# A change to a kernel

A Trainium2 kernel in Tile. Each change is traced through the code before it is run; then its result is given, and at the end why.

## The inputs

From the reference program:

~~~python
D_MODEL = 1024
BATCH = 1
SEQ = 256
DEPTH = 2
MIX_A = D_MODEL // 2
RET_HEADS = 4
RET_HEAD_DIM = (D_MODEL - MIX_A) // RET_HEADS
RET_WIDTH = RET_HEADS * RET_HEAD_DIM
IN_COLS = 2 * MIX_A + 4 * RET_WIDTH
CONV_WIDTH = 31
RET_CHUNK = 128
ROPE_BASE = 10000.0
S5_GROUP = 16
S5_GROUPS = D_MODEL // S5_GROUP
S5_STATE = 64
D_FF = 4 * D_MODEL
N_EVEN = (DEPTH + 1) // 2
N_ODD = DEPTH // 2
EPS = 1e-6
DEPTH_2 = 1
MEM_LEN = 256
GLA_HEADS = 4
GLA_DK = 64
GLA_DV = 128
GLA_RANK = 16
GLA_TAU = 16.0
GLA_CHUNK = 64
GLA_QK = GLA_HEADS * GLA_DK
GLA_V = GLA_HEADS * GLA_DV
FOX_HEADS = 4
FOX_HD = 128
FOX_W = FOX_HEADS * FOX_HD
FOX_BLOCK = 128
MEM_HEADS = 4
MEM_HD = 128
MEM_W = MEM_HEADS * MEM_HD
N_BRANCH = 3
BRANCH_W = 512
D_FF_2 = -(-8 * D_MODEL // (3 * 256)) * 256
IN_SIZES = (GLA_QK, GLA_QK, GLA_V, GLA_V, GLA_RANK,
            FOX_W, FOX_W, FOX_W, FOX_HEADS,
            MEM_W,
            N_BRANCH * D_MODEL)
IN_WIDTH = sum(IN_SIZES)
def setup_inputs(seed=0):
    out = dict(first_inputs(seed))
    for name, value in second_inputs(seed + 1).items():
        if name != "x":
            out[name + "_2"] = value
    return out
def setup_inputs(seed=0):
    import zlib
    import numpy as np
    out = dict(_drawn_inputs(seed))
    spreads = {}
    factors = {'conv_b': 8.0,
     'cln_g': 5.587,
     'cln_b': 8.0,
     's5_lam_re': 64.0,
     'g_mix_2': 3.464,
     'b_gla_a_2': 3.838,
     'g_gla_out_2': 8.0,
     'b_fox_f_2': 5.384,
     'g_fox_q_2': 8.0,
     'g_fox_k_2': 23.315,
     'g_mem_2': 8.0,
     'g_mem_q_2': 8.0,
     'g_mem_k_2': 8.0,
     'b_gate_2': 2.913,
     'g_ffn_2': 11.907}
    for name, (base, spread) in spreads.items():
        noise = np.random.default_rng([zlib.crc32(name.encode()), seed]).standard_normal(out[name].shape)
        drawn = base * np.exp(spread * noise) if base else spread * noise
        out[name] = jnp.asarray(drawn.astype(out[name].dtype))
    for name, factor in factors.items():
        out[name] = (out[name] * factor).astype(out[name].dtype)
    return out
~~~

## The kernel

This version passes the check below. Parts that the changes do not touch are left out, as marked.

~~~python
import math
from contextlib import ExitStack, contextmanager
import numpy as np
import concourse.bass as bass
from concourse import mybir
F32 = mybir.dt.float32
F32R = mybir.dt.float32r
U8 = mybir.dt.uint8
I32 = mybir.dt.int32
AF = mybir.ActivationFunctionType
ALU = mybir.AluOpType
MT = bass.MemoryType
T = 256
EPS = 1e-6
# ... lines 15 to 23 left out
def layout(v):
# ... lines 25 to 30 stand in the diff
    fox = np.zeros((128, 1), np.float32)
    fox[32:36, 0] = f(v["b_fox_f_2"])[0]
    vec = [cols(v["norm_g"]), cols(v["ada_b"]), cols(v["conv_b"]), cols(v["cln_g"]), cols(v["cln_b"]), cols(v["s5_d"]),
           cols(v["norm_f"]), cols(v["g_mix_2"]), cols(v["g_gla_out_2"]), cols(v["b_gla_a_2"]), cols(v["g_fox_q_2"]),
           cols(v["g_fox_k_2"]), cols(v["g_mem_2"]), cols(v["g_mem_q_2"]), cols(v["g_mem_k_2"]), cols(v["b_gate_2"]),
           cols(v["g_ffn_2"]), fox, cols(v["c"]),
# ... lines 37 to 44 stand in the diff
    d["w_out"] = dense(f(v["w_out"])[0], 512)
# ... lines 46 to 65 stand in the diff
    bc = []
    for r in ("re", "im"):
        b = f(v["s5_b_" + r])[0].reshape(2, 4, 16, 64, 16)
# ... lines 69 to 76 left out
    half = 64
# ... lines 78 to 86 left out
    ident = np.eye(128)
# ... lines 88 to 97 left out
class Fill:
    def __init__(self, *gens):
        self.gens = list(gens)
# ... lines 101 to 113 left out
    def drain(self, left=0):
        while len(self.gens) > left:
            for _ in self.gens.pop(0):
# ... lines 117 to 142 stand in the diff
        self.n = 0
# ... lines 144 to 150 left out
        self.tsteps, self.tj = (0, 1, 2, 2, 2), (2, 2, 2, 2)
        self.sq_tags = ("q2",) * 4
# ... lines 153 to 156 left out
        self.s4 = 4
        self.rates = (1.25, 0.375, (0, 0, 0), 0.25, (0, 0))
# ... lines 159 to 170 left out
        self.pc_tag = self.pb_tag = "at"
# ... lines 172 to 176 left out
    def each(fn, args):
        for a in args:
            fn(*a)
            yield
# ... lines 181 to 204 left out
    def held_at(self, ends):
        bb = self.nc.cur_bb.bb
        info = mybir.DependencyInfo(mybir.DependencyClass.NoSync, mybir.DependencyReason.DATA)
        m = len(bb.instructions)
        yield
        for i in list(bb.instructions)[m:]:
            if i.engine in ends:
                self.tc.add_manual_dep(i, ends[i.engine], info)
    def pinned(self, fill):
# ... lines 214 to 217 left out
        fill.drain()
# ... lines 219 to 221 left out
    def behind(self, fill, n=None):
        DVE = mybir.EngineType.DVE
        self.after(fill, self.rate if n is None else n, DVE, self.last(DVE))
    def q(self, what):
        return getattr(self.nc, self.queue.get(what, "sync"))
    def name(self, p):
        self.n += 1
        return f"{p}{self.n}"
    def sb(self, shape, dt=F32, tag=None):
        n = int(np.prod(shape[1:])) * (1 if dt == U8 else 4)
        tag = tag or ("s8" if n > 4096 else "s4" if n > 2048 else "s2" if n > 1024 else "s1" if n > 256 else "s0")
        return self.pools[tag].tile(shape, dt, name=self.name(tag), tag=tag)
    def ps(self, tag="at"):
        return self.psum[tag].tile([128, 512], F32, name=self.name(tag), tag=tag)
    def keep(self, shape, name, dt=F32):
        return self.cpool.tile(shape, dt, name=name)
    def load(self, src, kn, n):
        w = self.wr.tile([128, 2048], F32, name=self.name("w"), tag="w")[:, :kn * n].rearrange("p (k n) -> p k n", n=n)
        self.nc.sync.dma_start(w, src)
        return w
    def split(self, w, kn, n):
        hi = self.wh.tile([128, 2048], F32R, name=self.name("hi"), tag="hi")[:, :kn * n].rearrange("p (k n) -> p k n", n=n)
        lo = self.wh.tile([128, 2048], F32R, name=self.name("lo"), tag="lo")[:, :kn * n].rearrange("p (k n) -> p k n", n=n)
        m = kn // self.nsplit if kn % self.nsplit == 0 else kn
        for k in range(0, kn, m):
            self.hilo(hi[:, k:k + m], lo[:, k:k + m], w[:, k:k + m])
        return hi, lo
    def piece(self, name, j, k0=0, kn=8, n=256):
        src = self.I[name][j][:, k0:k0 + kn, :]
        return self.split(self.load(src, kn, n), kn, n)
    def hilo(self, hi, lo, h):
        self.nc.scalar.activation(hi, h, AF.Copy)
        self.nc.vector.tensor_tensor(lo, h, hi.bitcast(F32), op=ALU.subtract)
    def mm3(self, ps, sh, sl, mh, ml, start, stop):
        mm = self.nc.tensor.matmul
        mm(ps, sh, mh, start=start, stop=False, skip_group_check=True)
        mm(ps, sh, ml, start=False, stop=False, skip_group_check=True)
        mm(ps, sl, mh, start=False, stop=stop, skip_group_check=True)
    def lin(self, ps, W, act, ks, start=True, stop=True, cols=(0, 1)):
        for n, (k, ka) in enumerate(ks):
            for ci, c in enumerate(cols):
# ... lines 263 to 274 stand in the diff
        ve.tensor_scalar(g.bitcast(I32), v.bitcast(I32), -0.5, 1597463007.0, op0=ALU.mult, op1=ALU.add)
        for n in range(3):
            ve.scalar_tensor_tensor(t, v, -0.5, g, op0=ALU.mult, op1=ALU.mult)
            ve.tensor_tensor(t, t, g, op=ALU.mult)
            o = out if n == 2 and out is not None else g
            ve.scalar_tensor_tensor(o, t, 1.5, g, op0=ALU.add, op1=ALU.mult)
        return o
    def rsqrt_eps(self, ms, out=None):
# ... lines 283 to 324 stand in the diff
        nc.sync.dma_start(self.vec, self.I["vec"])
        self.ident = self.keep([128, 128], "ident")
# ... lines 327 to 333 stand in the diff
        c = self.col("c", 0, 8)
        t = self.sb([128, 8])
        nc.scalar.activation(t, c, AF.Tanh, scale=0.5)
# ... lines 337 to 343 left out
        ps = self.ps("fa")[:, 0:256]
# ... lines 345 to 376 left out
    def modv(self, l, which):
        return self.mod[l][:, 8 * which:8 * which + 8]
    def modg(self, l, which, norm):
        g = self.keep([128, 8], self.name("modg"))
# ... lines 381 to 390 stand in the diff
        with ExitStack() as es:
            for t, b in bufs.items():
                self.pools[t] = es.enter_context(self.tc.tile_pool(name=self.name("phase"), bufs=b, reuse_waits="tile"))
            yield
        self.pools = old
    def pair(self, tag="mm"):
        return self.ps(tag).rearrange("p (c t) -> p c t", c=2)
    def mixer0(self, x, h, fill, need, after_conv, each):
        nc = self.nc
        piece = self.piece
        def step_piece(*a):
            self.np = getattr(self, "np", 0) + 1
            if self.np > self.nofill:
                fill.step(self.rate)
            return piece(*a)
        K8 = [(k, k) for k in range(8)]
# ... lines 407 to 418 left out
        acc = self.sb([128, 4, T])
# ... lines 420 to 441 left out
        for s in range(2):
            dst = self.sb([128, 4, T])
            for j in range(2):
# ... lines 445 to 452 left out
                nc.vector.tensor_tensor(dst[:, 2 * j:2 * j + 2], t1, t2, op=ALU.add)
# ... lines 454 to 463 stand in the diff
            G = self.sb([128, 2, 2, T])
            nc.sync.dma_start(G, self.I["const"][:, C_G + 1024 * j:C_G + 1024 * j + 1024].rearrange("p (h m t) -> p h m t", h=2, m=2))
            po = self.pair("at")
# ... lines 467 to 475 left out
            sq, o = self.sb([128, 2, T], tag="q2"), self.sb([128, 2, T])
# ... lines 477 to 480 left out
        for j in range(2):
# ... lines 482 to 488 left out
            pb = self.spread(ms[j]).rearrange("p (a t) -> p a t", a=2)
# ... lines 490 to 502 stand in the diff
        for ch in range(4):
            nc.tensor.matmul(mu, self.inv512, acc[:, ch], start=ch == 0, stop=ch == 3)
        xc = acc
# ... lines 506 to 510 left out
                sq = self.sb([128, 2, T], tag="q2")
# ... lines 512 to 520 left out
        for ch in range(4):
# ... lines 522 to 526 left out
            self.hilo(ah[:, ch], al[:, ch], t)
        need()
# ... lines 529 to 542 stand in the diff
            hid[q] = hh, hl
            for j in range(2):
                ps = self.pair()
                self.lin(ps, self.piece(f"fc1_{l}", 2 * q + j), h, K8)
                r = self.sb([128, 2, T])
                nc.scalar.activation(r, ps, AF.Relu)
                if (2 * q + j) % 4 in self.sq_act[l]:
                    nc.scalar.activation(r, r, AF.Square)
                else:
                    nc.vector.tensor_tensor(r, r, r, op=ALU.mult)
                self.hilo(hh[:, 2 * j:2 * j + 2], hl[:, 2 * j:2 * j + 2], r)
                self.behind(fill)
                if l == 0:
                    self.paced(self.tsteps[3] if q else self.tsteps[4])
# ... lines 557 to 570 stand in the diff
        fc1(0)
        for q in range(8):
            if q < 7:
                fc1(q + 1)
            fc2(q)
    def tiny(self, shape=(128, 64), dt=F32):
        self.nt = getattr(self, "nt", 0) + 1
        return self.prep.tile(list(shape), dt, name=f"tiny{self.nt}")
# ... lines 579 to 584 left out
        tt = eng.tensor_tensor
        tt(t[0], a[0], b[0], op=ALU.mult)
        tt(t[1], a[1], b[1], op=ALU.mult)
        tt(o[0], t[0], t[1], op=ALU.subtract)
        tt(t[0], a[0], b[1], op=ALU.mult)
        tt(t[1], a[1], b[0], op=ALU.mult)
        tt(o[1], t[0], t[1], op=ALU.add)
# ... lines 592 to 617 left out
        nc, I, v = self.nc, self.I, self.nc.vector
# ... lines 619 to 642 left out
        c2 = float(np.float32(2 * math.pi - c1))
# ... lines 644 to 658 left out
        den, f, nr = self.early("ea"), [self.early(), self.early()], self.early("eb")
# ... lines 660 to 665 left out
        v.tensor_tensor(n, nr, lr, op=ALU.mult)
# ... lines 667 to 670 left out
        v.tensor_tensor(a, nr, li, op=ALU.mult)
# ... lines 672 to 709 left out
        bufs = {"V": 2, "bc": 3}.get(tag, 1)
# ... lines 711 to 763 left out
            pk = self.ps("fp")
# ... lines 765 to 786 left out
                pt = self.ps("fp")
# ... lines 788 to 797 left out
    def paced(self, n):
        ET = mybir.EngineType
        bb = self.nc.cur_bb.bb
        info = mybir.DependencyInfo(mybir.DependencyClass.NoSync, mybir.DependencyReason.DATA)
        ends = {e: self.last(e) for e in self.pins}
        if self.pin_sp:
            ends[ET.SP] = self.last(ET.SP)
        m = len(bb.instructions)
        self.tables.step(n)
        for i in list(bb.instructions)[m:]:
            if i.engine in ends:
                self.tc.add_manual_dep(i, ends[i.engine], info)
    def s5(self, x, u, fill, need, between, each, l=1):
        nc, v = self.nc, self.nc.vector
        H2 = self.sb([128, 16, 8, 16])
        for ih in range(2):
# ... lines 814 to 833 left out
        Y = self.sb([128, 8, 16, 16])
# ... lines 835 to 856 left out
        tt = v.tensor_tensor
        mt = []
# ... lines 859 to 877 left out
            pX = self.ps("mm").rearrange("p (i r d q) -> p i r d q", i=2, r=2, d=2)
# ... lines 879 to 895 left out
            t = [self.sb([128, 2, 8, 32], tag="q2") for _ in range(2)]
# ... lines 897 to 922 left out
        def finish(ih):
# ... lines 924 to 926 left out
            for t2 in range(2):
                po = self.ps("mm").rearrange("p (t e j) -> p t e j", t=4, e=4)
                for t in range(4):
                    src = Y[:, 4 * t2 + t, 8 * ih:8 * ih + 8].rearrange("p i c -> p (i c)")
                    nc.tensor.transpose(po[:, t].rearrange("p e j -> p (e j)"), src, self.ident)
                for e in range(4):
                    ut = u[:, ih, 4 * t2:4 * t2 + 4, e]
# ... lines 934 to 940 stand in the diff
# ... lines 941 to 959 left out
        between()
# ... lines 961 to 998 stand in the diff
            ps = self.pair()
            self.lin(ps, self.piece(name, j), h, [(k, k) for k in range(8)])
            d = dst[:, 2 * n:2 * n + 2]
            sq = self.sb([128, 2, T], tag="q2")
# ... lines 1003 to 1016 left out
        ms = self.ps(self.pc_tag)[:, 0:4]
# ... lines 1018 to 1024 left out
        sq = self.sb([128, 2, T], tag="q2")
# ... lines 1026 to 1031 left out
        nc.scalar.activation(t, t, AF.Tanh, scale=0.5)
        nc.scalar.activation(t, t, AF.Ln, scale=0.5, bias=self.half[0:z.shape[0], 0:1])
        nc.vector.scalar_tensor_tensor(out, z, 0.0, t, op0=ALU.min, op1=ALU.add)
    def memory(self):
        nc = self.nc
# ... lines 1037 to 1044 stand in the diff
            nc.scalar.activation(hh[:, c], m[:, c], AF.Copy, scale=g[:, c:c + 1])
            nc.vector.scalar_tensor_tensor(hl[:, c], m[:, c], g[:, c:c + 1], hh[:, c].bitcast(F32), op0=ALU.mult, op1=ALU.subtract)
        yield
# ... lines 1048 to 1078 stand in the diff
        tt = v.tensor_tensor
        K8 = [(k, k) for k in range(8)]
        rb2 = rb[:, None, :].to_broadcast([128, 2, T])
# ... lines 1082 to 1109 left out
        fill = Fill(self.each(gate, [(i, j) for i in range(3) for j in range(4)]))
        ps = self.ps()[:, :T]
        W = self.piece("w_small", 0, n=128)
# ... lines 1113 to 1119 left out
        pa = self.pair("at")
# ... lines 1121 to 1131 left out
        nc.scalar.activation(en, cm, AF.Exp, scale=-1.0)
# ... lines 1133 to 1136 left out
        tt(er, ep, rb2, op=ALU.mult)
        tt(en, en, rb2, op=ALU.mult)
        tt(eo, eo, rb2, op=ALU.mult)
# ... lines 1140 to 1144 left out
        nc.scalar.copy(cq, pc[:, 0:8].rearrange("p (b h) -> p b h", b=2))
        ncum = self.sb([4, T])
# ... lines 1147 to 1153 stand in the diff
            self.lin(pg, self.piece("w_in2", 4 + c), h, K8)
# ... lines 1155 to 1159 left out
        ps = self.pair()
        self.lin(ps, self.piece("w_in2", 0), h, K8)
        v.scalar_tensor_tensor(qi, ps, 0.125, er, op0=ALU.mult, op1=ALU.mult)
        ps = self.pair()
        self.lin(ps, self.piece("w_in2", 1), h, K8)
        tt(ki, ps, en, op=ALU.mult)
        tt(ko, ps, eo, op=ALU.mult)
# ... lines 1167 to 1218 left out
        fq, fk, fv = self.sb([128, 4, T]), self.sb([128, 4, T]), self.sb([128, 2, 512])
        rq = self.keep([128, 8, 2], "rq")
        A = self.sb([128, 4, 384])
        for g in range(2):
# ... lines 1223 to 1225 left out
            for a in range(2):
                hd = 2 * g + a
                for b, (o, nk) in enumerate(((0, 128), (128, 256))):
# ... lines 1229 to 1235 stand in the diff
            L = self.sb([128, 2, T])[:, :].rearrange("p a t -> p (a t)")
            for b, (o, nk) in enumerate(((0, 128), (128, 256))):
# ... lines 1238 to 1260 left out
        mk, mv = self.mk, self.mv
# ... lines 1262 to 1291 left out
        fill.drain()
        self.mark("b2.branch")
        mh, ml = self.sb([128, 8, T], F32R, "h"), self.sb([128, 8, T], F32R, "h")
        for n, i in enumerate((0, 1, 2)):
            for j in range(2):
                W = self.piece("w_br", i * 2 + j, kn=4, n=512)
                for c2 in range(2):
# ... lines 1299 to 1302 left out
                    if n:
# ... lines 1304 to 1325 stand in the diff
            hid[q] = hh, hl
            for j in range(nj):
# ... lines 1328 to 1334 left out
                tt(t, t, pu, op=ALU.mult)
# ... lines 1336 to 1349 stand in the diff
                up(q + 1)
            down(q)
    def build(self, stop=None):
        nc = self.nc
        with ExitStack() as es:
# ... lines 1355 to 1357 left out
            self.psum = {t: pool("ps" + t, b, space=MT.PSUM) for t, b in (("mm", 2), ("at", 4), ("fa", 1), ("fp", 1))}
            self.pools = {t: pool(t, b) for t, b in (("h", 2), ("s2", self.n2), ("q2", self.nq), ("s1", self.n1), ("s0", 12))}
# ... lines 1360 to 1366 stand in the diff
            if self.lam_first:
# ... lines 1368 to 1385 left out
            Fill(self.ada(0, 1), self.ada(0, 0)).drain()
            order = [(0, k) for k in (2, 3, 4, 5)] + [(1, k) for k in range(6)]
            ada = Fill(*((self.ada_v if (l, k) in self.onv else self.ada)(l, k) for l, k in order))
            need = lambda l, k: ada.drain(len(order) - 1 - order.index((l, k)))
            self.rate = self.rates[0]
            with self.phase(s4=self.m4, ap=1, cv=self.ncv):
                self.mark("norm0")
# ... lines 1393 to 1402 stand in the diff
            self.tables.gens.append(self.s5_turns())
            with self.phase(s4=4):
                self.mark("norm0f")
# ... lines 1406 to 1416 stand in the diff
            self.rate = self.rates[2]
            with self.phase(s8=4):
# ... lines 1419 to 1421 left out
                def between():
# ... lines 1423 to 1426 left out
                    ACT = mybir.EngineType.Activation
# ... lines 1428 to 1442 stand in the diff
                    self.after(mem, self.memat[1], mybir.EngineType.PE, glu_end)
                h = self.normed(x, r, self.modg(1, 4, 1), self.modv(1, 3))
                if not self.mempace:
                    self.after(mem, self.memat[1], mybir.EngineType.PE, glu_end)
# ... lines 1447 to 1485 stand in the diff
    from concourse.bass_utils import run_bass_kernel_spmd
# ... lines 1487 to 1495 stand in the diff
~~~

## The check

Each version is built for the chip and then run in the instruction-level simulator with its race detector on. The run must end, and the outputs must be finite and agree with the reference within bounds. A version can fail by a data race, a semaphore race, a deadlock, NaN or inf, wrong values, a read of memory that it has not written, or a refusal by the build. The simulator fills memory that was never written with NaN and refuses most reads of bytes that still belong to an earlier tile. Tile gives a tile its slot at its first write; tiles of one tag take their slots in the order in which the code first writes them, while other ready work may be reordered; a deadlock over slots is found when the kernel is built.

## Change 1, to the kernel above

~~~diff
--- before.py
+++ after.py
@@ -25,6 +25,7 @@
     f = lambda a: np.asarray(a)
     con = np.ascontiguousarray
     cols = lambda a: f(a).reshape(-1, 128).T
+    tokens = lambda a: con(a.reshape(2, 128, 1024).transpose(1, 0, 2))
     def dense(w, nc=256):
         K, N = w.shape
         return con(w.reshape(K // 128, 128, N // nc, nc).transpose(2, 1, 0, 3))
@@ -37,8 +38,10 @@
            f(v["conv_w"])[0].reshape(31, 4, 128).transpose(2, 1, 0).reshape(128, 124)]
     d = {"vec": con(np.concatenate(vec, 1))}
     assert d["vec"].shape[1] == NVEC
-    d["x"] = con(f(v["x"])[0].T.reshape(8, 128, T).transpose(1, 0, 2))
+    d["x"] = tokens(f(v["x"])[0])
     d["mem"] = con(f(v["mem_2"])[0].T.reshape(8, 128, T).transpose(1, 0, 2))
+    d["mem_t"] = tokens(f(v["mem_2"])[0])
+    d["norm_f"] = f(v["norm_f"]).reshape(1, 1024)
     d["ada"] = con(f(v["ada_w"]).reshape(2, 4, 2, 128, 6, 8, 4, 32).transpose(0, 4, 1, 3, 2, 6, 5, 7).reshape(2, 6, 4, 128, 2048))
     d["ada_t"] = con(f(v["ada_w"]).reshape(2, 1024, 6, 4, 2, 128).transpose(0, 2, 3, 5, 4, 1).reshape(2, 6, 4, 128, 2048))
     d["w_in"] = dense(f(v["w_in"])[0])
@@ -46,20 +49,22 @@
     for l in range(2):
         d[f"fc1_{l}"] = dense(f(v["w_fc1"])[l])
         d[f"fc2_{l}"] = dense(f(v["w_fc2"])[l], 512)
-    d["glu_a"] = dense(f(v["w_glu_a"])[0])
-    d["glu_b"] = dense(f(v["w_glu_b"])[0])
+    d["glu_a"] = dense(f(v["w_glu_a"])[0], 512)
+    d["glu_b"] = dense(f(v["w_glu_b"])[0], 512)
     w2 = f(v["w_in_2"])[0]
-    d["w_in2"] = dense(np.concatenate([w2[:, :1536], w2[:, 1552:3088], w2[:, 3092:]], 1))
+    w2m = np.concatenate([w2[:, :1536], w2[:, 1552:3088], w2[:, 3092:]], 1)
+    d["w_in2"] = dense(w2m)
+    d["w_v"] = con(np.stack([dense(a, 512)[0] for a in (f(v["w_in"])[0][:, 2048:2560], w2m[:, 512:1024], w2m[:, 2560:3072], f(v["w_mem_kv_2"])[0][:, 512:])]))
     small = np.zeros((1024, 128), np.float32)
     small[:, 0:16], small[:, 32:36] = w2[:, 1536:1552], w2[:, 3088:3092]
     d["w_small"] = dense(small, 128)
     d["w_a2"] = con(f(v["w_gla_a2_2"])[0])
-    d["w_mkv"] = dense(f(v["w_mem_kv_2"])[0])
+    d["w_mkv"] = dense(f(v["w_mem_kv_2"])[0][:, :512])
     d["w_br"] = con(np.concatenate([dense(f(v["w_branch_2"])[0, i], 512) for i in range(3)]))
-    d["w_out2"] = dense(f(v["w_out_2"])[0])
+    d["w_out2"] = dense(f(v["w_out_2"])[0], 512)
     d["w_gate"] = dense(f(v["w_ffn_gate_2"])[0])
     d["w_up"] = dense(f(v["w_ffn_up_2"])[0])
-    d["w_down"] = dense(f(v["w_ffn_down_2"])[0])
+    d["w_down"] = dense(f(v["w_ffn_down_2"])[0], 512)
     gp = lambda a: f(a)[0].reshape(2, 4, 16, 64).transpose(0, 3, 2, 1).reshape(128, 64)
     d["lam_re"], d["lam_im"] = con(gp(v["s5_lam_re"])), con(gp(v["s5_lam_im"]))
     d["lstep"] = con(f(v["s5_log_step"])[0].reshape(2, 4, 16).transpose(0, 2, 1).reshape(2, 64))
@@ -117,26 +122,22 @@
                 pass
         self.credit = 0.0
 class Sums:
-    def __init__(self, k, w=None, m=1):
-        self.k, self.w, self.m, self.n, self.ps = k, w or (lambda c: k.inv1024[:, 0:1]), m, 0, None
-    def add(self, x):
-        k, i = self.k, self.n
-        sq = k.sb([128, 2, T], tag=k.sq_tags[i])
-        k.nc.scalar.activation(sq, x[:, 2 * i:2 * i + 2], AF.Square)
-        self.total()
-        self.sq, self.n = sq, i + 1
-    def total(self):
-        k, m, n0 = self.k, self.m, 2 * self.n - 2
-        if n0 < 0:
-            return
-        self.ps = k.ps(k.pc_tag) if self.ps is None else self.ps
-        for n in (n0, n0 + 1):
-            for b in range(2):
-                k.nc.tensor.matmul(self.ps[:, m * b:m * b + m], self.sq[:, n - n0, 128 * b:128 * b + 128], self.w(n), start=n == 0 and b == 0,
-                                   stop=n == 7 and b == 1, skip_group_check=True)
-    def get(self):
-        self.total()
-        return self.ps[:, 0:2 * self.m].rearrange("p (b m) -> p b m", m=self.m)
+    def __init__(self, k):
+        self.k, self.ss, self.done = k, k.keep([128, 2, 2], k.name("ss")), set()
+    def add(self, x, b, m):
+        k = self.k
+        k.nc.scalar.activation(k.sb([128, 512], tag="q2"), x[:, b, 512 * m:512 * m + 512], AF.Square, scale=1 / 32, accum_out=self.ss[:, b, m:m + 1])
+        self.done.add((b, m))
+    def fill(self, x):
+        for b in range(2):
+            for m in range(2):
+                if (b, m) not in self.done:
+                    self.add(x, b, m)
+    def rsqrt(self, out, b):
+        k = self.k
+        t = k.sb([128, 1])
+        k.nc.vector.scalar_tensor_tensor(t, self.ss[:, b, 0:1], EPS, self.ss[:, b, 1:2], op0=ALU.add, op1=ALU.add)
+        k.rsqrt(t, out)
 class K:
     def __init__(self, tc, I, out, dbg):
         self.tc, self.nc, self.I, self.out, self.dbg = tc, tc.nc, I, out, dbg or {}
@@ -263,12 +264,16 @@
                 s = slice(c * 128, c * 128 + 128)
                 self.mm3(ps[:, ci], W[0][:, k, s], W[1][:, k, s], act[0][:, ka], act[1][:, ka],
                          start and n == 0 and ci == 0, stop and n == len(ks) - 1 and ci == len(cols) - 1)
-    def lin_tok(self, ps, W, act):
-        for k in range(8):
-            for c in range(2):
-                s = slice(c * 128, c * 128 + 128)
-                self.mm3(ps[:, c], act[0][:, k, s], act[1][:, k, s], W[0][:, k], W[1][:, k],
-                         k == 0 and c == 0, k == 7 and c == 1)
+    def tok_mm(self, ps, W, act, ks, start=True, stop=True):
+        mm = self.nc.tensor.matmul
+        halves, steps = (0, 1), list(enumerate(ks))
+        order = [(b, n) for b in halves for n in steps] if stop else [(b, n) for n in steps for b in halves]
+        for b, (n, (k, ka)) in order:
+            s = slice(128 * b, 128 * b + 128)
+            first, last = start and n == 0, stop and n == len(ks) - 1
+            mm(ps[b], act[0][:, ka, s], W[0][:, k], start=first, stop=False, skip_group_check=True)
+            mm(ps[b], act[1][:, ka, s], W[0][:, k], start=False, stop=False, skip_group_check=True)
+            mm(ps[b], act[0][:, ka, s], W[1][:, k], start=False, stop=last, skip_group_check=True)
     def rsqrt(self, v, out=None):
         ve = self.nc.vector
         g, t = self.sb(list(v.shape)), self.sb(list(v.shape))
@@ -283,42 +288,61 @@
         v = self.sb(list(ms.shape))
         self.nc.vector.tensor_scalar_add(v, ms, EPS)
         return self.rsqrt(v, out)
-    def sumsq(self, x, st=None):
-        st = st or Sums(self)
-        while st.n < 4:
-            st.add(x)
-        return st.get()
     def spread(self, cols, tag=None):
         n = cols.shape[1]
         pb = self.ps(tag or self.pb_tag)[:, :128 * n]
         for b in range(n):
             self.nc.tensor.matmul(pb[:, 128 * b:128 * b + 128], cols[:, b:b + 1].to_broadcast([128, 128]), self.ident, start=True, stop=True)
         return pb
+    def flipped(self, x, r=None):
+        nc = self.nc
+        for b in range(2):
+            for m in range(2):
+                yield b, m, self.flip(x, b, m, r)
+    def flip(self, x, b, m, r=None):
+        nc = self.nc
+        xs = x[:, b, 512 * m:512 * m + 512]
+        if r is not None:
+            t = self.sb([128, 512])
+            nc.vector.tensor_scalar_mul(t, xs, r[:, b:b + 1])
+            xs = t
+        ps = self.ps("mm").rearrange("p (c t) -> p c t", c=4)
+        for c in range(4):
+            nc.tensor.transpose(ps[:, c], xs[:, 128 * c:128 * c + 128], self.ident)
+        return ps
     def rms(self, x, st=None):
-        ms = self.sumsq(x, st)
-        return self.spread(self.rsqrt_eps(ms[:, :, 0]))
+        st = st or Sums(self)
+        st.fill(x)
+        r = self.keep([128, 2], self.name("rms"))
+        for b in range(2):
+            st.rsqrt(r[:, b:b + 1], b)
+        return r
     def gained(self, x, g):
         hh, hl = self.sb([128, 8, T], F32R, "h"), self.sb([128, 8, T], F32R, "h")
-        def make(j):
-            for c in (2 * j, 2 * j + 1):
-                self.nc.scalar.activation(hh[:, c], x[:, c], AF.Copy, scale=g[:, c:c + 1])
-                self.nc.vector.scalar_tensor_tensor(hl[:, c], x[:, c], g[:, c:c + 1], hh[:, c].bitcast(F32), op0=ALU.mult, op1=ALU.subtract)
+        def make(b, m):
+            ps = self.flip(x, b, m)
+            for c in range(4):
+                n, s = 4 * m + c, slice(128 * b, 128 * b + 128)
+                self.nc.scalar.activation(hh[:, n, s], ps[:, c], AF.Copy, scale=g[:, n:n + 1])
+                self.nc.vector.scalar_tensor_tensor(hl[:, n, s], ps[:, c], g[:, n:n + 1], hh[:, n, s].bitcast(F32), op0=ALU.mult, op1=ALU.subtract)
         return (hh, hl), make
+    def rowed(self, cols, out, tag=None):
+        for b in range(2):
+            self.nc.scalar.copy(out[:, 512 * b:512 * b + 512], self.spread(cols[:, 4 * b:4 * b + 4], tag))
     def col(self, name, i=0, n=1):
         a = VEC[name][0] + i
         return self.vec[:, a:a + n]
     def normed(self, x, r, g, shift):
         nc = self.nc
         hh, hl = self.sb([128, 8, T], F32R, "h"), self.sb([128, 8, T], F32R, "h")
-        for c in range(8):
-            h = self.sb([128, T])
-            nc.vector.scalar_tensor_tensor(h, x[:, c], g[:, c:c + 1], r, op0=ALU.mult, op1=ALU.mult)
-            nc.scalar.activation(hh[:, c], h, AF.Identity, bias=shift[:, c:c + 1])
-            nc.vector.scalar_tensor_tensor(hl[:, c], h, shift[:, c:c + 1], hh[:, c].bitcast(F32), op0=ALU.add, op1=ALU.subtract)
+        for b, m, ps in self.flipped(x, r):
+            h = self.sb([128, 4, 128])
+            for c in range(4):
+                n = 4 * m + c
+                nc.vector.tensor_scalar(h[:, c], ps[:, c], g[:, n:n + 1], shift[:, n:n + 1], op0=ALU.mult, op1=ALU.add)
+            o = slice(4 * m, 4 * m + 4), slice(128 * b, 128 * b + 128)
+            self.hilo(hh[:, o[0], o[1]], hl[:, o[0], o[1]], h)
         return hh, hl
-    def dump(self, name, ap):
-        if name in self.dbg:
-            self.nc.sync.dma_start(self.dbg[name], ap)
     def setup(self):
         nc = self.nc
         self.vec = self.keep([128, NVEC], "vec")
@@ -327,7 +351,7 @@
         nc.sync.dma_start(self.ident, self.I["const"][:, C_ID:C_ID + 128])
         self.half = self.keep([128, 1], "half")
         nc.vector.memset(self.half, 0.5)
-        for d in (1024, 512, 128):
+        for d in (512, 128):
             t = self.keep([128, 128], f"inv{d}")
             nc.gpsimd.memset(t, 1.0 / d)
             setattr(self, f"inv{d}", t)
@@ -381,10 +405,11 @@
         self.nc.vector.scalar_tensor_tensor(g, self.modv(l, which), 1.0, self.col("norm_g", 16 * l + 8 * norm, 8),
                                             op0=ALU.add, op1=ALU.mult)
         return g
-    def residual(self, x, j, ps, gate):
-        for c in range(2):
-            n = 2 * j + c
-            self.nc.vector.scalar_tensor_tensor(x[:, n], ps[:, c], gate[:, n:n + 1], x[:, n], op0=ALU.mult, op1=ALU.add)
+    def residual(self, x, b, m, ps, gate):
+        xs = x[:, b, 512 * m:512 * m + 512]
+        t = self.sb([128, 512])
+        self.nc.vector.tensor_tensor(t, ps, gate[:, 512 * m:512 * m + 512], op=ALU.mult)
+        self.nc.vector.tensor_tensor(xs, xs, t, op=ALU.add)
     @contextmanager
     def phase(self, **bufs):
         old = dict(self.pools)
@@ -454,10 +479,11 @@
             qk.append(dst)
         q, k = qk
         v = self.sb([128, 2, 512])
+        ps = [self.ps("mm") for _ in range(2)]
         for j in range(2):
-            ps = self.pair()
-            self.lin_tok(ps, step_piece("w_in", 8 + j), h)
-            nc.scalar.copy(v[:, :, 256 * j:256 * j + 256], ps)
+            self.tok_mm(ps, step_piece("w_v", 0, 4 * j, 4, 512), h, [(k, 4 * j + k) for k in range(4)], start=j == 0, stop=j == 1)
+        for b in range(2):
+            nc.scalar.copy(v[:, b], ps[b])
         rh, rl, ah, al = (self.sb([128, 4, T], F32R) for _ in range(4))
         os, ms = [], []
         for j in range(2):
@@ -490,13 +516,12 @@
             nc.vector.tensor_tensor(gs, gs, pb, op=ALU.mult)
             self.hilo(rh[:, 2 * j:2 * j + 2], rl[:, 2 * j:2 * j + 2], gs)
         self.mark("m0.ln")
-        po = [self.pair() for _ in range(2)] + [self.pair("at") for _ in range(2)]
+        po = [[self.ps("mm") for _ in range(2)], [self.ps("at") for _ in range(2)]]
         def out(k0, act, **kw):
             for m in range(2):
-                W = step_piece("w_out", m, k0, 4, 512)
-                for j in range(2):
-                    self.lin(po[2 * m + j], W, act, [(k, k) for k in range(4)], cols=(2 * j, 2 * j + 1), **kw)
-                    yield 2 * m + j
+                self.tok_mm(po[m], step_piece("w_out", m, k0, 4, 512), act, [(k, k) for k in range(4)], **kw)
+                for b in range(2):
+                    yield b, m
         fill.step(self.fills[0])
         self.paced(self.tsteps[0])
         mu = self.ps()[:, :T]
@@ -529,14 +554,15 @@
         self.paced(self.tsteps[1])
         for j in out(4, (rh, rl), stop=False):
             pass
-        for j in out(0, (ah, al), start=False):
-            self.residual(x, j, po[j], self.modv(0, 2))
-            each(j)
-            self.paced(self.tj[j])
+        self.rowed(self.modv(0, 2), self.grow)
+        for n, (b, m) in enumerate(out(0, (ah, al), start=False)):
+            self.residual(x, b, m, po[m][b], self.grow)
+            each(b, m)
+            self.paced(self.tj[n])
     def ffn(self, x, h, l, fill, need, each):
         nc = self.nc
         K8 = [(k, k) for k in range(8)]
-        acc = [self.pair("at") for _ in range(4)]
+        acc = [[self.ps("at") for _ in range(2)] for _ in range(2)]
         hid = {}
         def fc1(q):
             hh, hl = self.sb([128, 4, T], F32R), self.sb([128, 4, T], F32R)
@@ -557,14 +583,14 @@
         def fc2(q):
             if q == 7:
                 need()
-            for j in range(2):
-                W = self.piece(f"fc2_{l}", j, 4 * q, 4, 512)
-                for c2 in range(2):
-                    n = 2 * j + c2
-                    self.lin(acc[n], W, hid[q], K8[:4], start=q == 0, stop=q == 7, cols=(2 * c2, 2 * c2 + 1))
-                    if q == 7:
-                        self.residual(x, n, acc[n], self.modv(l, 5))
-                        each(n)
+                self.rowed(self.modv(l, 5), self.grow, "mm")
+            for m in range(2):
+                W = self.piece(f"fc2_{l}", m, 4 * q, 4, 512)
+                self.tok_mm(acc[m], W, hid[q], K8[:4], start=q == 0, stop=q == 7)
+                if q == 7:
+                    for b in range(2):
+                        self.residual(x, b, m, acc[m][b], self.grow)
+                        each(b, m)
                 self.behind(fill)
                 if l == 0:
                     self.paced(self.tsteps[3] if q else self.tsteps[4])
@@ -934,7 +960,7 @@
                     v.scalar_tensor_tensor(ut, ut, self.col("s5_d", 2 * e + ih), po[:, :, e], op0=ALU.mult, op1=ALU.add)
             nc.scalar.activation(u[:, ih], u[:, ih], AF.Gelu_apprx_tanh)
             for e in range(4):
-                self.hilo(zh[:, 2 * e + ih].rearrange("p (t j) -> p t j", t=8), zl[:, 2 * e + ih].rearrange("p (t j) -> p t j", t=8), u[:, ih, :, e])
+                self.hilo(zh[:, 2 * e + ih].rearrange("p (j t) -> p t j", t=8), zl[:, 2 * e + ih].rearrange("p (j t) -> p t j", t=8), u[:, ih, :, e])
         if self.warm:
             nc.scalar.activation(self.sb([128, 1]), self.half, AF.Gelu_apprx_tanh)
         tabs = {ip: load(ip) for ip in range(self.ahead)}
@@ -961,38 +987,43 @@
         need()
         hg = self.keep([128, 8], "hgate")
         v.tensor_scalar_mul(hg, self.modv(l, 2), 0.5)
-        ks = [(k, k) for k in (0, 2, 4, 6, 1, 3, 5, 7)]
-        for j in range(4):
-            pa, pb = self.pair(), self.pair("fp")
-            if j == 0:
-                with self.held_at(scanned):
-                    Wa, Wb = self.piece("glu_a", j), self.piece("glu_b", j)
-            else:
-                Wa, Wb = self.piece("glu_a", j), self.piece("glu_b", j)
-            self.lin(pa, Wa, z, ks)
-            self.lin(pb, Wb, z, ks)
-            t = self.sb([128, 2, T])
-            nc.scalar.activation(t, pb, AF.Tanh, scale=0.5)
-            v.scalar_tensor_tensor(t, t, 1.0, pa, op0=ALU.add, op1=ALU.mult)
-            for c in range(2):
-                n = 2 * j + c
-                xv = x[:, n].rearrange("p (j t) -> p t j", t=8)
-                v.scalar_tensor_tensor(xv, t[:, c].rearrange("p (t j) -> p t j", t=8), hg[:, n:n + 1], xv, op0=ALU.mult, op1=ALU.add)
-            each(j)
-            self.behind(fill, self.rates[2][2])
+        self.rowed(hg, self.grow)
+        ks = [[(n, 2 * n + ih) for n in range(4)] for ih in range(2)]
+        half = lambda name, m, ih: self.split(self.load(self.I[name][m][:, ih::2], 4, 512), 4, 512)
+        for m in range(2):
+            pa, pb = [self.ps("mm") for _ in range(2)], [self.ps() for _ in range(2)]
+            for ih in range(2):
+                if m == 0 and ih == 0:
+                    with self.held_at(scanned):
+                        Wb, Wa = half("glu_b", m, ih), half("glu_a", m, ih)
+                    self.tok_mm(pb, Wb, z, ks[ih], start=True, stop=False)
+                    self.tok_mm(pa, Wa, z, ks[ih], start=True, stop=False)
+                else:
+                    self.tok_mm(pb, half("glu_b", m, ih), z, ks[ih], start=ih == 0, stop=ih == 1)
+                    self.tok_mm(pa, half("glu_a", m, ih), z, ks[ih], start=ih == 0, stop=ih == 1)
+            for b in range(2):
+                t = self.sb([128, 512])
+                nc.scalar.activation(t, pb[b], AF.Tanh, scale=0.5)
+                v.scalar_tensor_tensor(t, t, 1.0, pa[b], op0=ALU.add, op1=ALU.mult)
+                s = slice(512 * m, 512 * m + 512)
+                v.tensor_tensor(t, t, self.grow[:, s], op=ALU.mult)
+                v.tensor_tensor(x[:, b, s], x[:, b, s], t, op=ALU.add)
+                each(b, m)
+            self.behind(fill, 2 * self.rates[2][2])
     def modulated(self, x, r, g, shift):
         u = self.sb([128, 2, 8, 4, 32])
-        for c in (0, 2, 4, 6, 1, 3, 5, 7):
-            h = self.sb([128, T])
-            self.nc.vector.scalar_tensor_tensor(h, x[:, c], g[:, c:c + 1], r, op0=ALU.mult, op1=ALU.mult)
-            self.nc.scalar.activation(u[:, c % 2, :, c // 2], h.rearrange("p (j s) -> p s j", s=8), AF.Identity, bias=shift[:, c:c + 1])
+        for b, m, ps in self.flipped(x, r):
+            for c in range(4):
+                n = 4 * m + c
+                o = u[:, n % 2, :, n // 2, 16 * b:16 * b + 16]
+                self.nc.scalar.activation(o, ps[:, c].rearrange("p (j s) -> p s j", s=8), AF.Identity, scale=g[:, n:n + 1], bias=shift[:, n:n + 1])
         return u
-    def tok(self, dst, name, js, h, rc):
-        for n, j in enumerate(js):
-            ps = self.pair()
-            self.lin_tok(ps, self.piece(name, j), h)
-            for b in range(2):
-                self.nc.scalar.activation(dst[:, b, 256 * n:256 * n + 256], ps[:, b], AF.Copy, scale=rc[:, b:b + 1])
+    def tok(self, dst, i, h, rc):
+        ps = [self.ps("mm") for _ in range(2)]
+        for j in range(2):
+            self.tok_mm(ps, self.piece("w_v", i, 4 * j, 4, 512), h, [(k, 4 * j + k) for k in range(4)], start=j == 0, stop=j == 1)
+        for b in range(2):
+            self.nc.scalar.activation(dst[:, b], ps[b], AF.Copy, scale=rc[:, b:b + 1])
     def heads(self, dst, name, js, h, g, rc, out=None):
         nc, v = self.nc, self.nc.vector
         for n, j in enumerate(js):
@@ -1037,8 +1068,9 @@
         self.mk, self.mv = self.mkv.tile([128, 4, T], F32, name="mk"), self.mkv.tile([128, 2, 512], F32, name="mv")
         m = self.wr.tile([128, 2048], F32, name="m", tag="w").rearrange("p (c t) -> p c t", c=8)
         nc.sync.dma_start(m, self.I["mem"])
-        rc = self.keep([128, 2], "rcm")
-        self.rsqrt_eps(self.sumsq(m)[:, :, 0], rc)
+        mt = self.wr.tile([128, 2048], F32, name="mt", tag="w").rearrange("p (b n) -> p b n", b=2)
+        nc.sync.dma_start(mt, self.I["mem_t"])
+        rc = self.rms(mt)
         g = self.col("g_mem", 0, 8)
         hh, hl = (self.memh.tile([128, 8, T], F32R, name=n) for n in ("mhh", "mhl"))
         for c in range(8):
@@ -1048,31 +1080,27 @@
         for n in range(2):
             self.heads(self.mk[:, 2 * n:2 * n + 2], "w_mkv", (n,), (hh, hl), self.col("g_mem_k"), rc)
             yield
-        for n in range(2):
-            self.tok(self.mv[:, :, 256 * n:256 * n + 256], "w_mkv", (2 + n,), (hh, hl), rc)
-            yield
+        self.tok(self.mv, 3, (hh, hl), rc)
+        yield
     def norm2_begin(self, x):
         v, nf = self.nc.vector, self.col("norm_f", 0, 8)
-        w = self.keep([128, 8, 2], "nw")
         self.gg = self.keep([128, 8], "gg")
         v.tensor_tensor(self.gg, nf, self.col("g_mix", 0, 8), op=ALU.mult)
-        v.memset(w[:, :, 0], 1.0 / 1024)
-        v.scalar_tensor_tensor(w[:, :, 1], nf, 1.0 / 1024, nf, op0=ALU.mult, op1=ALU.mult)
-        return Sums(self, lambda c: w[:, c], 2)
-    def norm2(self, x, st):
+        src = self.I["norm_f"]
+        self.nc.sync.dma_start(self.nrow, bass.AP(tensor=src.tensor, offset=src.offset, ap=[[0, 128], [1, 1024]]))
+        return Sums(self), Sums(self)
+    def norm2(self, x, sx, sy):
         nc, v = self.nc, self.nc.vector
-        nf = self.col("norm_f", 0, 8)
-        ms = self.sumsq(x, st)
-        rc, r1, t = self.keep([128, 2], "rc"), self.sb([128, 2]), self.sb([128, 2])
-        self.rsqrt_eps(ms[:, :, 0], r1)
-        v.tensor_tensor(t, r1, r1, op=ALU.mult)
-        v.tensor_tensor(t, t, ms[:, :, 1], op=ALU.mult)
+        rc, r1, t = self.keep([128, 2], "rc"), self.rms(x, sx), self.sb([128, 2])
+        sy.fill(x)
+        v.tensor_tensor(t, sy.ss[:, :, 0], sy.ss[:, :, 1], op=ALU.add)
+        v.tensor_tensor(t, t, r1, op=ALU.mult)
+        v.tensor_tensor(t, t, r1, op=ALU.mult)
         v.tensor_tensor(rc, r1, self.rsqrt_eps(t), op=ALU.mult)
         rb = self.keep([128, T], "rb")
         nc.scalar.copy(rb, self.spread(rc))
-        r = self.spread(r1)
-        for c in range(8):
-            v.scalar_tensor_tensor(x[:, c], x[:, c], nf[:, c:c + 1], r, op0=ALU.mult, op1=ALU.mult)
+        for b in range(2):
+            v.tensor_scalar_mul(x[:, b], x[:, b], r1[:, b:b + 1])
         return rc, rb
     def block2(self, x, h, rc, rb, each):
         nc, v = self.nc, self.nc.vector
@@ -1147,7 +1175,7 @@
         v.tensor_scalar_mul(ncum, cum, -1.0)
         self.mark("b2.gla")
         gv = self.sb([128, 2, 512])
-        self.tok(gv, "w_in2", (2, 3), h, rc)
+        self.tok(gv, 1, h, rc)
         gs = self.sb([128, 4, T])
         for c in range(2):
             pg = self.pair()
@@ -1229,7 +1257,7 @@
                     v.scalar_tensor_tensor(A[:, hd, o:o + nk], pn[:, 256 * a:256 * a + nk], cq[:, b, hd:hd + 1], causal[:, T - nk:], op0=ALU.add, op1=ALU.add)
         self.heads(fq, "w_in2", (6, 7), h, gq[:, 0:1], rc, rq[:, 0:4])
         self.heads(fk, "w_in2", (8, 9), h, self.col("g_fox_k"), rc)
-        self.tok(fv, "w_in2", (10, 11), h, rc)
+        self.tok(fv, 2, h, rc)
         def fox(hd, po):
             pl = self.ps()
             m, d = self.sb([128, 2]), self.sb([128, 2])
@@ -1304,22 +1332,24 @@
                         tt(gates[i][:, s], gates[i][:, s], gates[(0, 1, 2)[n - 1]][:, s], op=ALU.add)
                     if n == 2:
                         self.hilo(mh[:, s], ml[:, s], gates[i][:, s])
-        for j in range(4):
-            ps = self.pair()
-            self.lin(ps, self.piece("w_out2", j), (mh, ml), K8)
-            v.scalar_tensor_tensor(x[:, 2 * j:2 * j + 2], ps, 0.5, x[:, 2 * j:2 * j + 2], op0=ALU.mult, op1=ALU.add)
-            each(j)
-    def swiglu(self, x, h, rb):
+        for m in range(2):
+            ps = [self.ps() for _ in range(2)]
+            for j in range(2):
+                self.tok_mm(ps, self.piece("w_out2", m, 4 * j, 4, 512), (mh, ml), [(k, 4 * j + k) for k in range(4)], start=j == 0, stop=j == 1)
+            for b in range(2):
+                xs = x[:, b, 512 * m:512 * m + 512]
+                v.scalar_tensor_tensor(xs, ps[b], 0.5, xs, op0=ALU.mult, op1=ALU.add)
+                each(b, m)
+    def swiglu(self, x, h, r, rb):
         nc, v = self.nc, self.nc.vector
         tt = v.tensor_tensor
         K8 = [(k, k) for k in range(8)]
-        acc = [self.pair("at") for _ in range(4)]
+        acc = [[self.ps("at") for _ in range(2)] for _ in range(2)]
         hid = {}
         parts = ((0, 4), (4, 4), (8, 3))
         bc = rb[:, None, :].to_broadcast([128, 2, T])
-        rh = self.keep([128, T], "rh")
-        v.tensor_scalar_mul(rh, rb, 0.5)
-        bch = rh[:, None, :].to_broadcast([128, 2, T])
+        rh = self.keep([128, 2], "rh")
+        v.tensor_scalar_mul(rh, r, 0.5)
         def up(q):
             j0, nj = parts[q]
             hh, hl = self.sb([128, 8, T], F32R), self.sb([128, 8, T], F32R)
@@ -1336,14 +1366,16 @@
                 self.hilo(hh[:, 2 * j:2 * j + 2], hl[:, 2 * j:2 * j + 2], t)
         def down(q):
             j0, nj = parts[q]
-            for j in range(4):
-                self.lin(acc[j], self.piece("w_down", j, 2 * j0, 2 * nj), hid[q], [(k, k) for k in range(2 * nj)], start=q == 0, stop=q == 2)
+            for m in range(2):
+                for k0 in range(0, 2 * nj, 4):
+                    kn = min(4, 2 * nj - k0)
+                    W = self.piece("w_down", m, 2 * j0 + k0, kn, 512)
+                    self.tok_mm(acc[m], W, hid[q], [(k, k0 + k) for k in range(kn)], start=q == 0 and k0 == 0, stop=q == 2 and k0 + kn == 2 * nj)
                 if q == 2:
-                    s = slice(2 * j, 2 * j + 2)
-                    t = self.sb([128, 2, T])
-                    tt(t, acc[j], bch, op=ALU.mult)
-                    tt(x[:, s], t, x[:, s], op=ALU.add)
-                    nc.sync.dma_start(self.out[:, s], x[:, s])
+                    for b in range(2):
+                        xs = x[:, b, 512 * m:512 * m + 512]
+                        v.scalar_tensor_tensor(xs, acc[m][b], rh[:, b:b + 1], xs, op0=ALU.mult, op1=ALU.add)
+                        nc.sync.dma_start(self.out[:, b, 512 * m:512 * m + 512], xs)
         up(0)
         for q in range(3):
             if q < 2:
@@ -1360,7 +1392,8 @@
             self.dram = pool("dram", 1, space=MT.DRAM)
             rpool = lambda n, b: self.tc.tile_pool(name=n, bufs=b, side="right", reuse_waits="tile")
             self.setup()
-            x = self.keep([128, 8, T], "x")
+            x = self.keep([128, 2, 1024], "x")
+            self.grow = self.keep([128, 1024], "grow")
             prep_pool, prep_a = rpool("prep", 1), rpool("prepa", 1)
             self.prep, self.prep_a = prep_pool.__enter__(), prep_a.__enter__()
             prep = Fill(self.s5_prep())
@@ -1393,10 +1426,9 @@
                 h = self.normed(x, self.rms(x), self.modg(0, 1, 0), self.modv(0, 0))
                 self.mark("mixer0")
                 st = Sums(self)
-                self.mixer0(x, h, ada, lambda: need(0, 2), begin, lambda j: st.add(x))
+                self.mixer0(x, h, ada, lambda: need(0, 2), begin, lambda b, m: st.add(x, b, m))
                 need(0, 4)
                 self.after(ada, self.rates[4][1], mybir.EngineType.PE, self.last(mybir.EngineType.PE))
-                self.dump("x1", x)
             self.rate = self.rates[1]
             e_pool = self.tc.tile_pool(name="E", bufs=1, reuse_waits="tile")
             self.E = e_pool.__enter__().tile([128, 2, 64, 32], F32, name="E")
@@ -1406,11 +1438,10 @@
                 h = self.normed(x, self.rms(x, st), self.modg(0, 4, 1), self.modv(0, 3))
                 self.mark("ffn0")
                 st = Sums(self)
-                self.ffn(x, h, 0, ada, lambda: need(0, 5), lambda j: st.add(x))
+                self.ffn(x, h, 0, ada, lambda: need(0, 5), lambda b, m: st.add(x, b, m))
                 need(1, 1)
                 ada.settle()
                 self.tables.drain()
-                self.dump("x2", x)
             prep_pool.__exit__(None, None, None)
             tab_pools = ExitStack()
             self.tabs = {t: tab_pools.enter_context(rpool("tab" + t, b)) for t, b in self.ntab.items()}
@@ -1428,15 +1459,15 @@
                     self.after(mem, self.memat[0], ACT, self.last(ACT))
                 mem, mem_pools, memh_pool = None, ExitStack(), rpool("memh", 1)
                 st = Sums(self)
-                self.s5(x, u, ada, lambda: need(1, 2), between, lambda j: st.add(x))
+                self.s5(x, u, ada, lambda: need(1, 2), between, lambda b, m: st.add(x, b, m))
                 need(1, 4)
                 glu_end = self.last(mybir.EngineType.PE)
-                self.dump("x3", x)
             e_pool.__exit__(None, None, None)
             c_pool = self.tc.tile_pool(name="c2", bufs=1, reuse_waits="tile")
             self.c2 = c_pool.__enter__().tile([128, 1024], F32, name="c2")
             self.rate = self.rates[3]
-            with self.phase(s4=4):
+            with self.phase(s4=4, nr=1):
+                self.nrow = self.sb([128, 1024], tag="nr")
                 self.mark("norm1f")
                 r = self.rms(x, st)
                 if self.mempace:
@@ -1447,39 +1478,40 @@
                 self.crow()
                 self.mark("ffn1")
                 self.pc_tag, self.pb_tag = "fa", "fp"
-                st = self.norm2_begin(x)
+                sx, sy = self.norm2_begin(x)
                 made = []
-                def each(j):
-                    if j == 0:
+                def each(b, m):
+                    if not made:
                         made.append(self.gained(x, self.gg))
-                    made[0][1](j)
-                    st.add(x)
+                    made[0][1](b, m)
+                    sx.add(x, b, m)
+                    xs, ms = x[:, b, 512 * m:512 * m + 512], self.nrow[:, 512 * m:512 * m + 512]
+                    nc.vector.tensor_tensor(xs, xs, ms, op=ALU.mult)
+                    sy.add(x, b, m)
                 self.ffn(x, h, 1, ada, lambda: need(1, 5), each)
-                self.dump("x4", x)
             c_pool.__exit__(None, None, None)
             mem.step(self.memat[2])
             mem.drain()
             memh_pool.__exit__(None, None, None)
             with self.phase(s8=3, s4=self.s4, l2=6, ys=6):
                 self.mark("norm2")
-                rc, rb = self.norm2(x, st)
-                self.dump("x5", x)
+                rc, rb = self.norm2(x, sx, sy)
                 self.mark("block2")
                 st = Sums(self)
                 out = []
-                def each(j):
-                    if j == 0:
+                def each(b, m):
+                    if not out:
                         out.append(self.gained(x, self.col("g_ffn", 0, 8)))
-                    out[0][1](j)
-                    st.add(x)
+                    out[0][1](b, m)
+                    st.add(x, b, m)
                 self.block2(x, made[0][0], rc, rb, each)
             mem_pools.close()
             with self.phase(s8=4):
                 self.mark("norm2f")
-                rb = self.keep([128, T], "rb2")
-                nc.scalar.copy(rb, self.rms(x, st))
+                r, rb = self.rms(x, st), self.keep([128, T], "rb2")
+                nc.scalar.copy(rb, self.spread(r))
                 self.mark("swiglu")
-                self.swiglu(x, out[0][0], rb)
+                self.swiglu(x, out[0][0], r, rb)
 def kernel(**inputs):
     import concourse.bacc as bacc
     import concourse.tile as tile
@@ -1487,9 +1519,9 @@
     nc = bacc.Bacc("TRN2", target_bir_lowering=False, num_devices=1)
     arrays = {f"in_{n}_dram": a for n, a in layout(inputs).items()}
     I = {n[3:-5]: nc.dram_tensor(n, a.shape, mybir.dt.from_np(a.dtype), kind="ExternalInput").ap() for n, a in arrays.items()}
-    out = nc.dram_tensor("out_0_dram", (128, 8, T), F32, kind="ExternalOutput").ap()
+    out = nc.dram_tensor("out_0_dram", (128, 2, 1024), F32, kind="ExternalOutput").ap()
     with tile.TileContext(nc, schedule_with_timeline_sim=True) as tc:
         K(tc, I, out, None).build()
     r = run_bass_kernel_spmd(nc, [arrays], core_ids=[0])
     got = r.results[0]["out_0_dram"]
-    return np.ascontiguousarray(got.transpose(2, 1, 0).reshape(1, T, 1024))
+    return np.ascontiguousarray(got.transpose(1, 0, 2).reshape(1, T, 1024))
~~~

### Trace

1. Hunks in order.
   - `layout`: `x` and new `mem_t` become [128,2,1024] by `tokens`. `norm_f` (1,1024) and `w_v` (4,128,8,512) are new. `glu_*`, `w_out2`, `w_down` go to 512 columns; `w_mkv` keeps 512.
   - `Sums`: a kept `ss` [128,2,2], filled by Square with `accum_out`; scratch tag `q2`.
   - `tok_mm` replaces `lin_tok`: two banks, one per token half.
   - `flip`/`flipped` (tag `mm`, `s2`), `rms` (kept [128,2]), `gained`, `rowed`, `normed`; `inv1024` and `dump` go.
   - `residual` by (b, m), gate row in `grow`.
   - `mixer0`, `ffn`: banks re-paired, `rowed` added.
   - `finish`/glu: `z` in token order, half weights by `ih::2`; `modulated`, `tok` rewritten.
   - `memory`: `mt` in tag `w`. `norm2_begin`/`norm2`: `nrow`, two `Sums`.
   - `block2`, `swiglu`, `build`, output shape.

2. Host indices. Old `w_in` pieces 8 and 9 of 256 were columns 2048:2560, which is `w_v` 0. Old `w_in2` (2,3) is 512:1024 and (10,11) is 2560:3072, matching rows 1 and 2. Old `w_mkv` 2 and 3 is 512:1024, row 3, and `heads` still asks only for pieces 0 and 1. `w_down` has 2816/128 = 22 chunks, shape (2,128,22,512). The indices agree.

3. Is the mean of squares right? `scale=1 / 32` inside Square gives x²/1024; `ss[:, b, 0] + EPS + ss[:, b, 1]` is mean plus EPS. `fill` skips pairs in `done`, and after four `each` calls all four columns exist; in `rms(x)` without `st` it writes all four. Every byte of `ss` is written before `rsqrt`. The ACTIVATE accumulator sums along the free dimension, here one token's 512 features, as the Trainium skill's ScalarE pages describe. Closed.

4. `tok_mm` flags. First trip for `w_v` (j=0, `start=True, stop=False`): order n, then b; `ps[0]` and `ps[1]` are separate tiles, hence separate banks, and each gets `first` once at n=0. j=1: no start; b=0 runs all k, then b=1, `stop` on the last. A start in one bank cannot clear the other's bits: the PSUM page confines the zero region to one 2 KiB bank. The output is 512 fp32, one bank. In `mixer0`, `out(4, ..., stop=False)` starts four banks and `out(0, ..., start=False)` finishes them. In `down`, q=2: k0=0 takes kn=4, k0=4 takes kn=2, and stop is at 4+2=6. Right.

5. `spread` for `rowed`: stationary is a column broadcast, moving is the identity, so every output row is the vector of 128 features. Four such matmuls with `start=True` share a bank, at disjoint columns; clearing bits leaves data, and nothing accumulates. `out[:, 512*b...]` receives columns 4b to 4b+3. Who writes the gate first? In `mixer0` `need()` stands before; in `ffn` it is inside q==7, just before; in `s5` `hg` is written just before. `grow` is rewritten by later stages; Tile orders those writes after the earlier reads.

6. Could `rowed` starve a bank? `mixer0` holds two `mm` and two `at`; the default tag `at` has four buffers, leaving two, with `mu` already used. In `ffn` all four `at` are held, but the call passes `"mm"`, free between `fc1` pairs. In `s5` `at` has no visible long holder before `pb`. Closed.

7. `flip`. `xs` is [128 tokens, 512]; four fp32 transposes land in [128 features, 4, 128 tokens]. `normed` writes `hh[:, 4m:4m+4, 128b:128b+128]` over four trips, all 8x256. `hilo` subtracts `hi.bitcast(F32)`, same size. `modulated`: token 128b + 8j + s goes to u index s, 16b + j; n=5 (m=1, c=1) goes to u[:,1,:,2]. `finish` writes `zh[:, 2e+ih]` at position 8j + t, natural order, and 2·2+1=5 again. Middle trip right.

8. glu. `[:, ih::2]` for ih=1 gives chunks 1,3,5,7; `ks[1]` pairs (n, 2n+1). `pb` takes two `at`, `pa` two `mm`; m=1's `pb` takes the other two `at`, `pa` waits for m=0's evacuation, which depends on nothing later. Both weights under `held_at` use two `hi`/`lo` tiles of 2048 elements, the size and number the old pair held. 0.5·(1+tanh)·a·gate matches the old formula.

9. Does `gained` in `block2` lock? `mh, ml` hold both `h` buffers and are read by m=1. The first `each(0, 0)` wants a new `hh`, so its ACTIVATE must wait until m=1's matmuls end. The flips for (0,0) and (1,0) write two `mm` tiles and sit there. Do m=1's matmuls need `mm`? They use `self.ps()`, tag `at`: two tiles for m=0, two for m=1, four buffers. Their weights use `w`, `hi`, `lo`, not held by `gained`. Hence m=1 proceeds, `mh, ml` are freed, `hh, hl` are filled, and the flips for m=1 follow. In `ffn1`, `fc1(7)` is emitted before `fc2(7)`, so the old `h` is already read out. No cycle.

10. `norm2`. `each` makes h from x with `gg`, adds x² to `sx`, multiplies x by `nrow`, adds to `sy`. Tile orders the in-place multiply after the transposes and Square that read it. Then t = mean((x·nf)²)·r1², and `rc` = r1·rsqrt(t+EPS), and x becomes x·nf·r1: same algebra. `nrow` is filled by a DMA with source step 0, a repeated source, which the DMA page allows, and is read inside the same phase.

11. `memory`: `m` and `mt` share tag `w`, whose depth stands in left-out lines. Neither holder needs later work beyond this unyielded stretch, and `m`'s readers do not read `rc`. `tok` takes both `mm` without a yield, and releases them after two copies.

12. Operands. `residual` reads one PSUM input; `swiglu` scales by `rh[:, b:b+1]` with acc in PSUM and x in SBUF; GpSimd touches none of the new ones. Output [128,2,1024] transposed (1,0,2) yields token order. The x load is in left-out lines; both sides carry the same shape.

13. Space: `grow` adds 4096 bytes, `nr` 4096 in one phase; `inv1024` frees 512 and the old `rh` 1024. The pool counts are left out, so no total can be formed.

14. Forecast: no printed line yields a fault. The riskiest access is the `hh` write of `gained` in `block2`, closed by `ps = [self.ps() for _ in range(2)]`, which keeps m=1 off `mm`. Remaining doubt is the unseen space total and left-out users of removed names. A pass is expected.

Verdict before the run: it passes the check (chance of passing: 82 in 100).

### Result

The version passed the check. It also gave the right result on a Trainium2 chip.

## Why change 1 passed

A near version deadlocked:

~~~text
DeadlockException: Deadlock detected!
Tile at679_4896 (needed by I-4897, InstMatmult from kernel.py::295) is waiting for a slot of tag 'at' of pool 'psat' (bufs=4); all of that tag's slots are held by at385_2436, at386_2437, at387_2438, at388_2439.
Tile h778_5452 (needed by I-5453, InstDMACopy from kernel.py::879) is waiting for a slot of tag 'h' of pool 'h' (bufs=2); all of that tag's slots are held by h729_5155, h732_5170.
Tile dm740_5209 (needed by I-5219, InstMemset from kernel.py::897) is waiting for a slot of tag 'dm' of pool 'tabdm' (bufs=2); all of that tag's slots are held by dm730_5158, dm734_5176.
[cut]
~~~

From that version to this one:

~~~diff
--- before.py
+++ after.py
@@ -327,7 +327,7 @@
                 self.nc.vector.scalar_tensor_tensor(hl[:, n, s], ps[:, c], g[:, n:n + 1], hh[:, n, s].bitcast(F32), op0=ALU.mult, op1=ALU.subtract)
         return (hh, hl), make
-    def rowed(self, cols, out):
+    def rowed(self, cols, out, tag=None):
         for b in range(2):
-            self.nc.scalar.copy(out[:, 512 * b:512 * b + 512], self.spread(cols[:, 4 * b:4 * b + 4]))
+            self.nc.scalar.copy(out[:, 512 * b:512 * b + 512], self.spread(cols[:, 4 * b:4 * b + 4], tag))
     def col(self, name, i=0, n=1):
         a = VEC[name][0] + i
@@ -584,5 +584,5 @@
             if q == 7:
                 need()
-                self.rowed(self.modv(l, 5), self.grow)
+                self.rowed(self.modv(l, 5), self.grow, "mm")
             for m in range(2):
                 W = self.piece(f"fc2_{l}", m, 4 * q, 4, 512)
~~~

The tightest place is the gate row in `ffn`. `acc = [[self.ps("at") for _ in range(2)] for _ in range(2)]` takes four `at` tiles, and the pool is built with `("at", 4)`. They are freed only after `residual` has read them, and `residual` also reads `self.grow`, which `rowed` fills from a tile of `spread`.

`spread` allocates `self.ps(tag or self.pb_tag)`, and `pb_tag` is `"at"` until `self.pc_tag, self.pb_tag = "fa", "fp"` before the second `ffn`. Without a tag, the `l = 0` call asks for a fifth `at` tile: `rowed` waits for `acc`, and `acc` waits for `rowed`.

The near version's message says this: at679_4896, needed by an InstMatmult, waits on tag 'at' (bufs=4), held by at385_2436 to at388_2439. Counted from the hunk headers, line 295 of kernel.py is the matmul in `spread`; the four holders, numbered 385 to 388 in a row, match the four `self.ps("at")` calls of `acc`. The `h` and `dm` lines are likely consequences, and the list is cut.

`self.rowed(self.modv(l, 5), self.grow, "mm")` moves the tile to `mm`, two buffers whose `fc1` tiles are released by Relu without needing `acc` or `grow`. The kernel before the change also held four `at` tiles, but its `residual` took gate columns and needed no `rowed`. The rule, a slot frees only after its last reader, rests on the code and the message.

The trace in hindsight. The forecast was right. Step 6 decided it: "In `ffn` all four `at` are held, but the call passes `"mm"`" names the tag in the near version's message, 4 held of 4, and the argument that keeps the passing version off it. 

Step 14 names the `hh` write of `gained` in `block2` as riskiest; its account is sound, but no run of a version with that tile on `mm` is shown. The result settles the doubts left over in steps 6, 11, 12 and 13: the unseen holders of `at` in `s5`, the depth of tag `w`, the x load, and the space total. Those rested on left-out lines.

To carry over. When a change adds a helper that takes a PSUM tile inside a stretch where accumulators hold every buffer of a tag, resolve the helper's default tag at that call. If releasing the accumulators depends on the helper's output, it must draw from another tag as long as they hold every buffer of its own at that call.
